# A change to a kernel

A Trainium2 kernel in Tile. Each change is traced through the code before it is run; then its result is given, and at the end why.

## The inputs

From the reference program:

~~~python
D_MODEL = 1024
BATCH = 1
SEQ = 2048
DEPTH = 1
MIX_WIDTH = D_MODEL
ATT_WIDTH = MIX_WIDTH // 2
RWKV_WIDTH = MIX_WIDTH - ATT_WIDTH
HD_ATT = 64
H_ATT = ATT_WIDTH // HD_ATT
HD_RWKV = 64
H_RWKV = RWKV_WIDTH // HD_RWKV
Q_LORA = 256
KV_LATENT = 128
IDX_HEADS = 8
IDX_DIM = 64
TOPK_MAX = 256
Q_BLOCK = 128
NUM_BUCKETS = 32
MAX_DISTANCE = 128
DECAY_LORA = 64
AAA_LORA = 64
GATE_LORA = 160
GN_EPS = 64e-5
ATT_COLS = Q_LORA + KV_LATENT + IDX_DIM + IDX_HEADS
RWKV_COLS = 3 * RWKV_WIDTH + DECAY_LORA + AAA_LORA + GATE_LORA
IN_COLS = ATT_COLS + RWKV_COLS
D_FF = -(-8 * D_MODEL // 768) * 256
NORM_EPS = 1e-6
kernel_name = "hybrid_dsa_rwkv7_sandwich_adaln"
~~~

The reference program's inputs, by name, type and shape:

~~~text
x: float32 [1, 2048, 1024]
c: float32 [1, 1024]
rel_bias: float32 [32, 8]
ada_w: float32 [1, 1024, 6144]
ada_b: float32 [1, 6144]
mix_pre_norm: float32 [1, 1024]
mix_post_norm: float32 [1, 1024]
ffn_pre_norm: float32 [1, 1024]
ffn_post_norm: float32 [1, 1024]
w_in: float32 [1, 1024, 2280]
q_norm: float32 [1, 256]
w_uq: float32 [1, 256, 8, 64]
w_idx_q: float32 [1, 256, 8, 64]
kv_norm: float32 [1, 128]
idx_k_norm: float32 [1, 64]
w_uk: float32 [1, 8, 128, 64]
w_uv: float32 [1, 8, 128, 64]
mu_shift: float32 [1, 1824]
w0: float32 [1, 512]
w_decay_up: float32 [1, 64, 512]
a0: float32 [1, 512]
w_aaa_up: float32 [1, 64, 512]
w_gate_up: float32 [1, 160, 512]
k_k: float32 [1, 512]
k_a: float32 [1, 512]
r_k: float32 [1, 8, 64]
ln_x_gain: float32 [1, 512]
ln_x_bias: float32 [1, 512]
w_out: float32 [1, 1024, 1024]
w_ffn_gate: float32 [1, 1024, 2816]
w_ffn_up: float32 [1, 1024, 2816]
w_ffn_down: float32 [1, 2816, 1024]
~~~

## The kernel

This version passes the check below. Parts that the changes do not touch are left out, as marked.

~~~python
import math
from contextlib import ExitStack
import concourse.bass as bass
import concourse.tile as tile
from concourse import mybir
F32 = mybir.dt.float32
F32R = mybir.dt.float32r
BF = mybir.dt.bfloat16
I32 = mybir.dt.int32
AF = mybir.ActivationFunctionType
OP = mybir.AluOpType
AX = mybir.AxisListType
PSUM = bass.MemoryType.PSUM
DRAM = bass.MemoryType.DRAM
P = 128
T = 2048
NB = T // P
G = 512
NG = T // G
D = 1024
DK = D // P
H = 8
# ... lines 23 to 25 left out
KV = 128
# ... lines 27 to 33 left out
def f32(ap):
    return ap.bitcast(F32)
# ... lines 36 to 45 left out
    e.ident = c.tile([P, P], F32, name="ident")
    nc.vector.tensor_scalar(e.ident, jp, 0.0, None, op0=OP.is_equal)
# ... lines 48 to 60 left out
def mm3(nc, out, lh, ll, rh, rl, first, last, more=False):
# ... lines 62 to 70 left out
C = 64
NC = T // C
GC = G // C
DECAY = math.exp(-0.5)
def modulations(e, pool, ps_, row_, d):
    nc = e.nc
    for part, gain, row in ((4, d.ffn_pre, None), (3, None, None), (2, d.mix_post, d.gm), (5, d.ffn_post, d.gf)):
# ... lines 78 to 85 left out
        for n in range(2):
            o = part * D + n * G
            acc = pool.tile([P, G], F32, name="acc", bufs=1)
            wts = []
            for k in range(DK + 1):
                if k < DK:
                    wts.append(pool.tile([P, G], F32, name="wada", bufs=2))
# ... lines 93 to 118 left out
def phase_in(e, c_in, ada_w, ada_b, x, w_in, pre_gain, q_norm, kv_norm, idx_k_norm,
# ... lines 120 to 122 left out
    lo, hi = slice(0, 64), slice(64, 128)
    with ExitStack() as ctx:
        pool = ctx.enter_context(tc.tile_pool(name="a", bufs=2, reuse_waits="tile"))
        psum = ctx.enter_context(tc.tile_pool(name="a_ps", bufs=6, space=PSUM, reuse_waits="tile"))
# ... lines 127 to 129 left out
        def ps_():
            return psum.tile([P, G], F32, name="mm", bufs=7)
# ... lines 132 to 140 left out
        hs = {}
        def prep(g):
# ... lines 143 to 159 left out
            def turn(k):
                hh = pool.tile([P, G], F32R, name="hh", bufs=9)
                hl = pool.tile([P, G], F32R, name="hl", bufs=9)
                tp = ps_()
# ... lines 164 to 178 left out
        def rows(k):
            wr = pool.tile([P, D], F32, name="wr", bufs=3)
            ks = slice(k * P, (k + 1) * P)
# ... lines 182 to 188 left out
        def modulation(q):
            acc = tmp().rearrange("p (a n) -> p a n", a=2)
# ... lines 191 to 202 left out
            qs = slice(2 * q, 2 * q + 2)
# ... lines 204 to 288 left out
        ps = ps_()
# ... lines 290 to 294 left out
        strict = cst([64, 64], "strict")
        nc.gpsimd.memset(strict, 1.0)
        nc.gpsimd.affine_select(strict, strict, pattern=[[1, 64]], compare_op=OP.is_gt, fill=0.0, base=0, channel_multiplier=-1)
# ... lines 298 to 321 left out
        def split(i):
# ... lines 323 to 336 left out
            ready.append((wh, wl))
        def product(g, b):
            if g == 0 and b in HEAD:
                return heads[HEAD.index(b)]
            wh, wl = ready.pop(0)
            M = sum(n for _, n in BLOCKS[b])
            v = lambda t, k: t[:, k * P:k * P + M]
            ps = ps_()
            for k, (hh, hl) in enumerate(hs[g]):
                mm3(nc, ps[:M], v(wh, k), v(wl, k), hh, hl, k == 0, k == DK - 1)
            return ps
        def shift(ps, j, rows, out):
            t2 = tmp(w=G + 1)
            nc.vector.tensor_copy(t2[rows, 0:1], edge[rows, j:j + 1])
            nc.scalar.activation(t2[rows, 1:], ps[rows], AF.Copy, scale=mu[rows, j:j + 1])
            nc.vector.tensor_copy(edge[rows, j:j + 1], t2[rows, G:G + 1])
            nc.vector.scalar_tensor_tensor(out[rows], ps[rows], omu[rows, j:j + 1], t2[rows, 0:G], op0=OP.mult, op1=OP.add)
        stat = psum.tile([NS, G], F32, name="st", bufs=1)
        def total(i, sq, first=False, last=False):
            n = sq.shape[0]
            nc.tensor.matmul(stat, pick[:n, i, :], sq, start=first, stop=last)
        def spread(cols, rh, rl):
            rb = ps_()[0:cols.stop - cols.start]
# ... lines 360 to 362 left out
        def halves(t, name, bufs):
            h, l = (pool.tile([P, G], F32R, name=name, bufs=bufs) for _ in range(2))
# ... lines 365 to 367 left out
        def job(g, b, st):
            gsl = slice(g * G, (g + 1) * G)
            if b in ("iq", "q", "k"):
                wh, wl = ready.pop(0)
                src = st["ckvs"] if b == "k" else st["cqs"]
                outs = []
                for m in range(4):
                    ps = ps_()
                    for k, (sh, sl) in enumerate(src):
                        ws = slice(k * 512 + m * P, k * 512 + (m + 1) * P)
                        mm3(nc, ps, wh[:, ws], wl[:, ws], sh, sl, k == 0, k == len(src) - 1)
                    out = {"iq": d.iqT, "q": d.qT, "k": d.kT}[b]
                    s = 0.125 if b == "q" else 1.0
                    t = pool.tile([P, D], F32, name="xt", bufs=4).rearrange("p (i t) -> p i t", i=2)
                    h, l = (t[:, i].bitcast(F32R) for i in range(2))
                    nc.scalar.activation(h, ps, AF.Copy, scale=s)
                    nc.vector.scalar_tensor_tensor(l, ps, s, f32(h), op0=OP.mult, op1=OP.subtract)
                    nc.sync.dma_start(out[:, m * P:(m + 1) * P, gsl].rearrange("i p t -> p i t"), t)
                return
            ps = product(g, b)
            if b < 3:
                t = pool.tile([P, G], F32, name=f"cq{b}", bufs=1)
                st["cq", b] = t
                nc.scalar.activation(t, ps, AF.Copy)
                sq = tmp()
                nc.vector.tensor_tensor(sq, t, t, op=OP.mult)
# ... lines 394 to 396 left out
                if b == 1:
                    nc.vector.tensor_tensor(sq, sq, st.pop("sq"), op=OP.add)
                yield
                total(3 + b, sq, first=b == 1)
            elif b == 3:
                t = pool.tile([P, G], F32, name="ik", bufs=1)
# ... lines 403 to 409 stand in the diff
                shift(ps, 14, th3, g2)
                nc.scalar.activation(g2[th3], g2[th3], AF.Tanh, scale=0.5)
                nc.vector.tensor_scalar(g2[th3], g2[th3], 0.5, 0.5, op0=OP.mult, op1=OP.add)
                st["gd2"] = x2 = pool.tile([P, G], F32R, name="gd2", bufs=1)
                nc.scalar.activation(x2[th3], g2[th3], AF.Copy)
# ... lines 415 to 417 left out
                total(6, sq[lo])
            elif b == 16:
# ... lines 420 to 422 left out
                nc.scalar.activation(t[lo], t[lo], AF.Tanh)
                for s, o, n in ((lo, hi, "xd"), (hi, lo, "xa")):
# ... lines 425 to 427 left out
            elif b == 17:
# ... lines 429 to 434 left out
            elif 8 <= b < 12:
# ... lines 436 to 440 left out
                nc.scalar.activation(sq, k, AF.Square, scale=kkc[:, m:m + 1])
                yield
                yield
                total(m, sq, last=m == 3)
# ... lines 445 to 466 left out
            elif 4 <= b < 8:
                m = b - 4
                ms = slice(m * P, (m + 1) * P)
# ... lines 470 to 476 left out
                RA = pool.tile([P, GC, 2 * C], F32, name="RA", bufs=1)
                BK = pool.tile([P, GC, 2 * C], F32, name="BK", bufs=1)
                sg, ta = tmp(), tmp()
                for s, n, up, dst, bias in ((lo, "xd", up_d, sg, w0h), (hi, "xa", up_a, ta, a0h)):
                    ps = ps_()
                    nc.tensor.matmul(ps, up[:, ms], st[n], start=True, stop=False)
                    nc.tensor.matmul(ps, up_l[s, ms], st[n][s], start=False, stop=True)
                    nc.scalar.activation(dst, ps, AF.Tanh, scale=0.5, bias=bias[:, mc])
                rb = spread(ms, *st["rn"])
# ... lines 486 to 490 left out
                dec = pool.tile([P, GC, C + 1], F32, name="dec", bufs=1)
# ... lines 492 to 494 left out
                for i, s in enumerate((lo, hi)):
                    nc.scalar.activation(e.pc[:, 2 * m + i, g * GC:(g + 1) * GC], dec[s, :, C], AF.Copy)
# ... lines 497 to 499 left out
                nc.gpsimd.tensor_tensor(RA[:, :, 0:C], ck(r), dec[:, :, 1:], op=OP.mult)
                nc.gpsimd.tensor_tensor(BK[:, :, C:], ck(k), ck(L), op=OP.mult)
                nc.vector.scalar_tensor_tensor(RA[:, :, C:], ck(kkn), -1.0, dec[:, :, 0:C], op0=OP.mult, op1=OP.mult)
                nc.vector.scalar_tensor_tensor(ta, ta, 1.0, kkn, op0=OP.add, op1=OP.mult)
                nc.vector.scalar_tensor_tensor(BK[:, :, 0:C], ck(ta), 0.5, ck(L), op0=OP.mult, op1=OP.mult)
                yield
                nc.sync.dma_start(d.bk[g][lo, m], BK[lo])
                nc.sync.dma_start(d.rav[g][lo, m, :, 0:2 * C], RA[lo])
                for i in range(2):
                    nc.sync.dma_start(d.bk[g][hi, m, :, i * C:(i + 1) * C], BK[hi, :, (1 - i) * C:(2 - i) * C])
# ... lines 510 to 520 stand in the diff
                    nc.sync.dma_start(d.sysA[g][half, hs].rearrange("h c s t -> s (h c) t"),
                                      A[h, :, :, h].rearrange("s i c t -> s (i c) t"))
                nc.sync.dma_start(d.sysB[g][hs].rearrange("h c s t -> s (h c) t"),
                                  A[0:32, :, :, 32:64].rearrange("s i c t -> s (i c) t"))
            else:
                m = b - 12
                ms = slice(m * P, (m + 1) * P)
# ... lines 528 to 533 left out
                ps = ps_()
# ... lines 535 to 537 left out
                for s, o in ((lo, 2 * C), (hi, C)):
                    nc.sync.dma_start(d.rav[g][s, m, :, o:o + C], vc[s].rearrange("p (c t) -> p c t", t=C))
                pg = ps_()
                mm3(nc, pg, wgh[:, ms], wgl[:, ms], *st["gd"], True, False)
                nc.tensor.matmul(pg, wg2[0:96, ms], st["gd2"][0:96], start=False, stop=True)
# ... lines 543 to 545 left out
                ps = ps_()
# ... lines 547 to 550 left out
        side = []
# ... lines 552 to 554 left out
        def poke(a):
            r = next(a, StopIteration)
            more.discard(a)
            if r is StopIteration:
                side.remove(a)
            elif r:
# ... lines 561 to 573 left out
        for i, (g, b) in enumerate(jobs):
# ... lines 575 to 594 left out
            if g > 0 and b == order[0]:
                side.append(inverse(e, ipool, ps_, g - 1, d, pool.tile([P, 2 * D], F32, name="sys", bufs=1)))
# ... lines 597 to 611 left out
def inverse(e, pool, ps_, g, d, wide):
# ... lines 613 to 631 left out
    inv = d.inv[g]
    for half in range(2):
        hs = slice(half * 32, half * 32 + 32)
# ... lines 635 to 637 left out
        X1 = pool.tile([32, 2 * GC, 32], F32, name="X1", bufs=1)
# ... lines 639 to 645 left out
        X2 = pool.tile([P, 4, 32], F32, name="X2", bufs=1)
# ... lines 647 to 657 left out
    for p in range(NP + 1):
# ... lines 659 to 664 left out
        if p < NP:
            ps = ps4()
            for x in range(4):
                nc.tensor.transpose(ps[:, x, 0:32], x1[:, 4 * x:4 * x + 4, :], e.ident[0:32, 0:32])
# ... lines 669 to 674 left out
        if p > 0:
            hs = slice(2 * p - 2, 2 * p)
            for q in range(4):
                nc.sync.dma_start(inv[hs, :, 0:32, 32:64].rearrange("h (a q) s t -> q s (h a) t", q=4)[q], XO[q * 32:q * 32 + 32])
        if p < NP:
# ... lines 680 to 684 left out
            for x in range(4):
                nc.vector.tensor_tensor(CB[:, x], ps[:, x, None, 0:32].to_broadcast([P, 4, 32]), e.b32, op=OP.mult)
# ... lines 687 to 689 left out
def key_chunks(n):
    out = []
    while n > 640:
        out.append(512)
# ... lines 694 to 697 left out
def key_groups(n, most):
    out = [[]]
    for c in key_chunks(n):
        if len(out[-1]) == most or (out[-1] and out[-1][-1] != 512):
            out.append([])
# ... lines 703 to 709 stand in the diff
UN = max(len(u) for u in UNITS)
SPANS = (0.371, 0.754, 0.902, 1.062, 1.128, 1.075, 0.315, 0.286)
UW = max(sum(b + 1 for b in u) for u in UNITS) * P
def rank_rows():
    import numpy as np
    from statistics import NormalDist
    nd = NormalDist()
    out = np.zeros((P, 4, NB - 2), np.float32)
    for i, b in enumerate(b for u in UNITS for b in u):
# ... lines 719 to 726 left out
def select_steps(e, pool, psum, ps_, ranks, rel_bias, onehot, d):
    nc = e.nc
    lo, hi = slice(0, 64), slice(64, 128)
    K = float(TOPK)
    out = []
    def at(u, pos, f, *a):
        out.append((ends[u] + (ends[u + 1] - ends[u]) * pos, len(out), lambda: f(*a)))
    ends = [sum(SPANS[:i]) / sum(SPANS) for i in range(len(SPANS) + 1)]
    first = {u: sum(len(v) for v in UNITS[:i]) for i, u in enumerate(UNITS)}
# ... lines 736 to 742 stand in the diff
    v32, u32, t32 = (pool.tile([P, 32], F32, name=n, bufs=1) for n in ("v32", "u32", "t32"))
    row = pool.tile([1, 4, 2 * UN], F32, name="row", bufs=1)
    def start():
        raw = pool.tile([P, UW], F32, name="acc", bufs=3)[:, 0:T]
# ... lines 747 to 754 stand in the diff
            gsl = slice(g * G, (g + 1) * G)
# ... lines 756 to 764 stand in the diff
        i8 = pool.tile([P, 8], I32, name="i8", bufs=1)
        nc.gpsimd.iota(i8, pattern=[[1, 8]], base=0, channel_multiplier=0)
        nc.vector.tensor_copy(iota8, i8)
        nc.vector.memset(v32, 0.0)
        nc.vector.memset(u32, 0.0)
        t = junk()
        wide = f32(t)[32:64, 256:]
        st["oh"], st["rb"] = wide[:, 0:384], wide[:, 384:384 + H]
        nc.sync.dma_start(st["oh"], onehot)
        nc.sync.dma_start(st["rb"], rel_bias)
        cmb = t[:, 0:4 * P].rearrange("p (i t) -> p i t", i=2)
        nc.vector.memset(cmb[:, 0, P:], BIG)
        nc.vector.memset(cmb[:, 1, 0:P], 0.0)
        nc.vector.tensor_copy(cmb[:, 0, 0:P], cm)
        nc.vector.tensor_copy(cmb[:, 1, P:], cm)
        for i in range(2):
            nc.sync.dma_start(d.mask[i][:, 0:2 * P], cmb[:, i, :])
# ... lines 782 to 788 stand in the diff
    def space(bs):
        a = pool.tile([P, UW], F32, name="acc", bufs=3)
        o = 0
        for b in bs:
# ... lines 793 to 820 stand in the diff
        return pool.tile([P, T], BF, name="ajunk", bufs=1)
    def moments(bs, j):
        b = bs[j]
        if j == 0:
            st[bs] = {"s1": small("s1"), "s2": small("s2"), "n": len(bs)}
        s = st[bs]
        W = (b + 1) * P
        v = accs[b][:, 0:W - P:moment_step(W)]
        n = v.shape[1]
        nc.scalar.activation(junk()[:, 0:n], v, AF.Copy, accum_out=s["s1"][:, j:j + 1])
        nc.scalar.activation(junk()[:, 0:n], v, AF.Square, accum_out=s["s2"][:, j:j + 1])
# ... lines 832 to 846 left out
        inv, tn = small("inv")[:, 0:n], small("tn", bufs=3)[:, 0:n]
        most, least = small("most")[:, 0:n], small("least")[:, 0:n]
        nc.vector.tensor_tensor(inv, v, dn, op=OP.mult)
        nc.vector.tensor_tensor(v, v, z, op=OP.mult)
        nc.vector.scalar_tensor_tensor(tn, s1, -1.0, v, op0=OP.mult, op1=OP.subtract)
        nc.vector.tensor_scalar(most, inv, 2.0, None, op0=OP.mult)
        nc.vector.tensor_scalar(least, inv, 1.0 / 6.0, None, op0=OP.mult)
        s.update(inv=inv, most=most, least=least, tn=tn, f=None, half=half)
    def count(bs, j):
# ... lines 856 to 859 left out
        nc.scalar.activation(junk()[:, 0:W], accs[b], AF.Sign, bias=s["tn"][:, j:j + 1], accum_out=s["sg"][:, j:j + 1])
    def move(bs):
# ... lines 862 to 881 left out
        if k < SEARCH:
# ... lines 883 to 887 left out
            now = small("now")[:, 0:n]
# ... lines 889 to 952 left out
    def mask(bs, j):
# ... lines 954 to 965 left out
    def repair(bs, j):
# ... lines 967 to 969 left out
        eq = pool.tile([P, T], BF, name="ajunk", bufs=1)[:, 0:W]
# ... lines 971 to 981 left out
        with e.tc.If(nc.vector.value_load(s["go"][0:1, m:m + 1])):
# ... lines 983 to 994 left out
            with e.tc.If(nc.vector.value_load(go[0:1, 0:1])):
# ... lines 996 to 1009 left out
                mask(bs, j)
# ... lines 1011 to 1019 left out
        at(0, 0.6 + 0.04 * h, bias, h)
    for u, bs in enumerate(UNITS):
        steps = [(space, bs)]
        pieces = []
        for b in bs:
            o = 0
# ... lines 1026 to 1042 stand in the diff
        for j in range(nb):
            at(u + 1, 0.005 * j, moments, bs, j)
        at(u + 1, 0.04, guess, bs)
        at(u + 1, 0.06, guess2, bs)
        for i in range(SEARCH):
# ... lines 1048 to 1056 left out
        for j in range(nb):
            at(u + 2, fn * (0.7 + 0.25 * j / nb), mask, bs, j)
# ... lines 1059 to 1066 left out
def merge(main, side, done=0.9):
    n, m = len(main), len(side)
    j = 0
    for i, f in enumerate(main):
        while j < m and j * n * done <= i * m:
            side[j]()
            j += 1
        f()
    for f in side[j:]:
        f()
def phase_att(e, w_uv, d):
    tc, nc = e.tc, e.nc
    with ExitStack() as ctx:
        pool = ctx.enter_context(tc.tile_pool(name="at", bufs=1, reuse_waits="tile"))
        psum = ctx.enter_context(tc.tile_pool(name="at_ps", bufs=2, space=PSUM, reuse_waits="tile"))
        lo, hi = slice(0, 64), slice(64, 128)
        cth = pool.tile([P, NB, P], F32R, name="cth")
        ctl = pool.tile([P, NB, P], F32R, name="ctl")
        ks = pool.tile([P, H, T], F32R, name="ks")
        toep = pool.tile([P, H, 2 * P], F32, name="toep")
        wv = pool.tile([P, H, 64], F32, name="wv")
        def keys(g):
            gsl = slice(g * G, (g + 1) * G)
            def latent():
                cr = pool.tile([P, G], F32, name="ckr")
                nc.sync.dma_start(cr, d.ckv[:, gsl])
                tp = psum.tile([P, G], F32, name="pt", bufs=3)
# ... lines 1094 to 1105 left out
        B = {}
        def block(b):
# ... lines 1108 to 1121 left out
            sums = pool.tile([P, 2, H], F32, name="sums", bufs=2)
            if W <= T // 2:
                nc.vector.memset(sums[:, 1, :], 0.0)
            ysb = pool.tile([P, 512], F32, name="ysb")
            B[b] = qh, ql, mk, nb, sums, ysb
        probs = {}
        def logits(b, hg):
            W = (b + 1) * P
            near = max(W - 2 * P, 0)
            steps = []
            def piece(h, i, o, pieces):
                if h == 0 and i == 0 and b != ORDER[0]:
                    block(b)
                qh, ql, mk, nb, sums, ysb = B[b]
# ... lines 1136 to 1139 left out
                sp = psum.tile([P, 2 * G], F32, name="s")
# ... lines 1141 to 1153 left out
            def exps(h):
                prs, mx, nx = probs[b, h]
                sums = B[b][4]
# ... lines 1157 to 1161 left out
            for h in range(hg * 4, hg * 4 + 4):
# ... lines 1163 to 1166 left out
                last = steps[-1]
                steps[-1] = lambda last=last, h=h: (last(), exps(h))
            return steps
        def values(b, hg):
            st = {}
            def step(kb):
                if kb == 0:
                    st["o"] = psum.tile([P, G], F32, name="o", bufs=1)
                tp = psum.tile([P, G], F32, name="pt", bufs=3)
# ... lines 1176 to 1192 left out
            def project():
                sums, ysb = B[b][4:]
# ... lines 1195 to 1205 left out
            def turn():
                ysb = B.pop(b)[5]
                tp = psum.tile([P, G], F32, name="pt", bufs=3)
# ... lines 1209 to 1233 left out
        done, late = 0, []
        for i, (b, hg) in enumerate(units):
            nxt, made = prep.pop(b, []) if hg == 0 else [], 0
# ... lines 1237 to 1241 left out
            if i == 0:
# ... lines 1243 to 1245 left out
                nxt = nxt[:a] + nxt[a + 4:]
            if b >= 6:
                nxt = [f for i, f in enumerate(nxt) for f in [f] + [lambda: next(mods, None)] * (i % 2 > 0)]
            steps, after = values(b, hg)
            merge(steps[:1] + late[:1] + steps[1:2] + late[1:] + steps[2:], nxt)
            late = after
        for f in late:
            f()
        for _ in mods:
# ... lines 1255 to 1267 left out
def scan_steps(e, pool, psum, d):
    tc, nc = e.tc, e.nc
    lo, hi = slice(0, 64), slice(64, 128)
    AHEAD = 3
# ... lines 1272 to 1276 left out
    mask = cst([P, P], "amask")
# ... lines 1278 to 1289 left out
    NZ = AHEAD
# ... lines 1291 to 1296 left out
    for i in range(2):
# ... lines 1298 to 1302 left out
        nc.vector.tensor_copy(z[lo, :, 0:C], e.ident[lo, None, 0:64].to_broadcast([64, H, 64]))
        IRs.append(z)
    pairs, ATs, As, Qs, Ys = {}, {}, {}, {}, {}
    def ps_():
        return psum.tile([P, 4, P], F32, name="wk", bufs=4)
    def queue(p):
        return nc.sync if p else nc.scalar
    def load(p):
        g, o = p * 2 // GC, p * 2 % GC
        BK = pool.tile([P, 4, 2, 2 * C], F32, name="BK", bufs=2)
        ARV = pool.tile([P, 4, 2, 3 * C], F32, name="ARV", bufs=2)
        queue(p).dma_start(BK, d.bk[g][:, :, o:o + 2, :])
        queue(p).dma_start(ARV, d.rav[g][:, :, o:o + 2, :])
        pairs[p] = {"BK": BK, "ARV": ARV}
    def load_t(p):
        g, o = p * 2 // GC, p * 2 % GC
# ... lines 1319 to 1325 left out
    def load_r(x):
        for i, s in enumerate((lo, hi)):
            nc.sync.dma_start(IRs[x % 2][lo, i::2, C:], d.rav[x // GC][s, :, x % GC, 0:C])
    def load_y(p):
        g, o = p * 2 // GC, p * 2 % GC * C
# ... lines 1331 to 1335 left out
    def turn(x):
        ARV, c = pairs[x // 2]["ARV"], x % 2
        ps = ps_()
        for m in range(4):
            nc.tensor.transpose(ps[:, m, :], ARV[:, m, c, C:], e.ident)
        ph = ps.rearrange("p m (r x) -> p m r x", r=2)
# ... lines 1342 to 1360 stand in the diff
        for m in range(4):
            nc.tensor.transpose(ps[:, m, :], BK[:, m, c, :], e.ident)
        nc.scalar.activation(ATs[x][:, :, 0:C], ps.rearrange("p m (r x) -> p (m r) x", r=2), AF.Copy)
    def first(x):
        Z, Aa = Zs[x % NZ], As.pop(x)
        ps = ps_()
        for m in range(4):
            for i, (s, o) in enumerate(((lo, hi), (hi, lo))):
                nc.tensor.matmul(ps[s, m, 0:64], Aa[o, 2 * m + i, :], Z[o, m, 2 * i, 64:128], start=True, stop=True)
        nc.scalar.activation(Z[:, :, 1, 64:128], ps[:, :, 0:64], AF.Copy)
    def apply(x):
        Z, TT, c = Zs[x % NZ], TTs[x // 2 % 2], x % 2
        ps = ps_()
        for m in range(4):
            nc.tensor.matmul(ps[:, m, :], TT[:, c, m, :], Z[:, m, 1, :], start=True, stop=True)
        nc.scalar.activation(Z[lo, :, 0, :], ps[lo], AF.Copy)
        nc.scalar.activation(Z[hi, :, 2, :], ps[hi], AF.Copy)
    def transition(x, u):
        Z, AT, IR = Zs[x % NZ], ATs[x], IRs[x % 2]
        if u == 0:
            Qs[x] = pool.tile([P, H, P], F32, name="Q", bufs=2)
        hs = slice(4 * u, 4 * u + 4)
        ps = ps_()
        for j in range(4):
            h = 4 * u + j
            nc.tensor.matmul(ps[:, j, :], Z[:, h // 2, h % 2 * 2, :], AT[:, h, :], start=True, stop=True)
        nc.vector.tensor_tensor(Qs[x][:, hs, :], ps, IR[:, hs, :], op=OP.add)
        if u:
            del ATs[x]
    def advance(x):
        p, c = x // 2, x % 2
        if c == 0:
            Ys[p] = (pool.tile([P, 2, H, 64], F32, name="ysb", bufs=2), pool.tile([P, 2, H], F32, name="var", bufs=2))
        ysb, var = Ys[p]
        Q, sn, so = Qs.pop(x), S[(x + 1) % 2], S[x % 2]
        ps = psum.tile([P, H, 64], F32, name="st", bufs=1)
        for h in range(H):
# ... lines 1398 to 1408 stand in the diff
        nc.vector.reciprocal(var[hi], var[hi])
        yv = ysb.rearrange("p c h x -> p (c h) x")
        nc.gpsimd.tensor_tensor(yv[hi], yv[hi],
                                var.rearrange("p c h -> p (c h)")[hi, :, None].to_broadcast([64, 2 * H, 64]), op=OP.mult)
        yield
        bv, gt = pairs.pop(p)["y"]
        ps = ps_()
        for m in range(4):
            for c in range(2):
                nc.tensor.transpose(ps[:, m, c * C:(c + 1) * C], ysb[hi, c, 2 * m:2 * m + 2, :], e.ident[hi, 64:128])
        nc.vector.tensor_tensor(gt, ps, gt, op=OP.mult)
# ... lines 1420 to 1428 left out
    for t in range(-AHEAD - 2, NC + 3):
        steps = []
        add = lambda f, *a: steps.append(lambda: f(*a))
# ... lines 1432 to 1437 left out
            if x < 0:
                add(load_t, 0)
        if t % 2 == 1 and 0 < (t + 3) // 2 < NP:
            add(load_t, (t + 3) // 2)
        if 0 <= t + 2 < NC:
# ... lines 1443 to 1453 stand in the diff
                add(transition, t + 1, u)
            if u == 0 and new:
                add(first, x)
        if 0 <= t + 2 < NC:
            add(apply, t + 2)
# ... lines 1459 to 1463 left out
            add(gen, ("end", (t - 3) // 2), None)
        ticks.append(steps)
    return ticks
def phase_scan(e, ranks, rel_bias, onehot, ipool, d):
    with ExitStack() as ctx:
        pool = ctx.enter_context(e.tc.tile_pool(name="rw", bufs=1, reuse_waits="tile"))
        spool = ctx.enter_context(e.tc.tile_pool(name="ix", bufs=1, reuse_waits="tile"))
        psum = ctx.enter_context(e.tc.tile_pool(name="rw_ps", bufs=4, space=PSUM, reuse_waits="tile"))
        side = select_steps(e, spool, psum, lambda: psum.tile([P, G], F32, name="aux", bufs=1), ranks,
                            rel_bias, onehot, d)
        main = [f for steps in scan_steps(e, pool, psum, d) for f in steps]
        j = 0
        for i, f in enumerate(main):
            while i > 0 and j < len(side) and side[j][0] * len(main) <= i:
                side[j][1]()
                j += 1
            f()
            if i == 1:
                last = inverse(e, ipool, lambda: psum.tile([P, G], F32, name="aux", bufs=1), NG - 1, d,
                               spool.tile([P, T], F32, name="xm", bufs=1))
            if i % 8 == 7 and i > 30:
                next(last, None)
        for x in side[j:]:
            x[1]()
def phase_out(e, x, w_out, raw, after, d):
    tc, nc = e.tc, e.nc
    with ExitStack() as ctx:
        pool = ctx.enter_context(tc.tile_pool(name="op", bufs=2, reuse_waits="tile"))
        psum = ctx.enter_context(tc.tile_pool(name="op_ps", bufs=6, space=PSUM, reuse_waits="tile"))
        def turned():
            return psum.tile([P, G], F32, name="ot", bufs=2)
# ... lines 1495 to 1497 left out
        def weights(k):
            wr = raw()
            nc.sync.dma_start(wr, w_out[k * P:(k + 1) * P, :])
            nc.scalar.activation(woh[:, k, :], wr, AF.Copy)
            eng = nc.vector if k % 2 else nc.gpsimd
            eng.tensor_tensor(wol[:, k, :], wr, f32(woh[:, k, :]), op=OP.subtract)
        def rows(b):
# ... lines 1505 to 1515 left out
        def finish(b, ps, xt):
            mix = pool.tile([P, D], F32, name="mix")
            s2, ss = pool.tile([P, 2], F32, name="os2"), pool.tile([P, 1], F32, name="oss")
            for n in range(2):
                nsl = slice(n * G, (n + 1) * G)
                junk = pool.tile([P, G], BF, name="ojunk", bufs=1)
                nc.scalar.activation(junk, ps[n], AF.Square, accum_out=s2[:, n:n + 1])
# ... lines 1523 to 1532 left out
        def out():
            return [psum.tile([P, G], F32, name="om") for _ in range(2)]
        ys = [rows(0)]
        gm = pool.tile([P, D], F32, name="gm", bufs=1)
        ps = [out(), out()]
# ... lines 1538 to 1561 left out
KH = DK // 2
# ... lines 1563 to 1565 left out
def phase_ffn(e, x, w_out, w_gate, w_up, w_down, scf, shf, out, d):
    tc, nc = e.tc, e.nc
    with ExitStack() as ctx:
# ... lines 1569 to 1574 left out
        def prep(g):
# ... lines 1576 to 1589 left out
            def turn(k, ps_):
                tp = ps_()
# ... lines 1592 to 1611 left out
        def sums(s, k, keep=False):
# ... lines 1613 to 1629 left out
        STEPS = [(q, i) for q in ("A11", "A12", "S2", "S1", "S3", "S4", "A22") for i in range(FH)]
# ... lines 1631 to 1671 left out
        psum = ctx.enter_context(tc.tile_pool(name="ff_ps", bufs=8, space=PSUM, reuse_waits="tile"))
        for n in ("T2", "B22", "T3", "T4"):
            R[n] = [pool.tile([P, 2, G], F32R, name=f"h{n}_{k}", bufs=1) for k in range(KH)]
        def bank():
            return psum.tile([P, G], F32, name="b", bufs=8)
# ... lines 1677 to 1705 left out
        def multiply(s, f, q, t):
# ... lines 1707 to 1711 left out
            for k in range(KH):
                ks = slice(k * P, (k + 1) * P)
# ... lines 1714 to 1836 left out
        def last(s, n, ts):
# ... lines 1838 to 1841 left out
        ENDS = 2
        for s in range(NG // SUP):
# ... lines 1844 to 1849 left out
            steps = [(2, lambda s=s, i=i: down(s, i), lambda t, s=s, i=i: reduce_(s, i, t), (s, i)) for i in range(len(STEPS) - ENDS)]
# ... lines 1851 to 1857 left out
        nxt, held = 0, 0
# ... lines 1859 to 1864 left out
        side = {}
# ... lines 1866 to 1876 left out
        for s in range(1, NG // SUP):
            steps = [lambda s=s, i=i, k=k: plain(s, i, k) for i in range(2) for k in range(KH)]
            steps += [lambda s=s, k=k: sums(s, k) for k in range(KH)]
            for i, f in enumerate(steps):
                side.setdefault((s - 1, 5 + 4 * i), []).append(f)
# ... lines 1882 to 1887 left out
        for i, (n, _, run, key) in enumerate(items):
# ... lines 1889 to 1892 left out
            run(made.pop(i))
# ... lines 1894 to 1899 left out
            for f in side.pop(key, []):
                f()
        assert not later and not side
def hybrid(tc, x, c, rel_bias, ada_w, ada_b, mix_pre_norm, mix_post_norm, ffn_pre_norm, ffn_post_norm,
           w_in, q_norm, w_uq, w_idx_q, kv_norm, idx_k_norm, w_uk, w_uv, mu_shift, w0, w_decay_up, a0, w_aaa_up,
           w_gate_up, k_k, k_a, r_k, ln_x_gain, ln_x_bias, w_out, w_ffn_gate, w_ffn_up, w_ffn_down, buckets, ranks, out):
# ... lines 1906 to 1913 left out
    with ExitStack() as ctx:
        e = setup(tc, ctx)
        e.pc = e.consts.tile([64, H, NC], F32, name="pc")
        dp = ctx.enter_context(tc.tile_pool(name="dram", bufs=1, space=DRAM))
        d = Env()
# ... lines 1919 to 1925 stand in the diff
                         ("inv", [H, GC, C, C])):
            setattr(d, n, [dram(f"{n}{g}", shape) for g in range(NG)])
        d.mask = [dram(f"mask{b}", [P, max(b + 1, 2) * P], BF) for b in range(NB)]
        d.toep = dram("toep", [H, P, 384])
        d.yT = dram("yT", [D, T])
        d.hT = [dram(f"hT{g}", [DK, P, G]) for g in range(NG)]
        LEFT = ("A11", "A12", "A22", "S1", "S2", "S3", "S4")
        d.act = [{(q, i): dram(f"act{s}_{q}_{i}", [P, G]) for q in LEFT for i in range(FH)} for s in range(NG // SUP)]
        d.hS = {(n, k): dram(f"h{n}_{k}", [P, G]) for n in ("T2", "T3", "T4") for k in range(KH)}
        d.dT = [[dram(f"dT{i}_{j}", [P, 2, G]) for j in range(2)] for i in range(FH)]
        d.x1 = [dram(f"x1_{b}", [P, D]) for b in range(NB)]
        d.gm, d.gf = dram("gm", [P, D]), dram("gf", [P, D])
        with tc.tile_pool(name="inv", bufs=1, reuse_waits="tile") as ipool:
            e.BD = ipool.tile([P, 4, 4, 32], F32, name="BD")
            nc.gpsimd.memset(e.BD, 0.0)
            phase_in(e, c, ada_w, ada_b, x, w_in, mix_pre_norm, q_norm, kv_norm, idx_k_norm, w_idx_q, w_uq, w_uk, mu_shift, w0, w_decay_up, a0, w_aaa_up, w_gate_up,
                     k_k, k_a, r_k, ln_x_gain, ln_x_bias, ipool, d)
            phase_scan(e, ranks, rel_bias, buckets, ipool, d)
        phase_att(e, w_uv, d)
        phase_ffn(e, x, w_out, w_ffn_gate, w_ffn_up, w_ffn_down, e.scf, e.shf, out, d)
_INS = ['x', 'c', 'rel_bias', 'ada_w', 'ada_b', 'mix_pre_norm', 'mix_post_norm', 'ffn_pre_norm', 'ffn_post_norm',
# ... lines 1947 to 1949 left out
def kernel(**inputs):
# ... lines 1951 to 1957 left out
    for name in _INS:
        a = _np.ascontiguousarray(inputs[name])
        arrays[f"in_{name}_dram"] = a
        args.append(nc.dram_tensor(f"in_{name}_dram", a.shape, _mybir.dt.from_np(a.dtype), kind="ExternalInput").ap())
    for name, a in (("buckets", bucket_rows()), ("ranks", rank_rows())):
        arrays[f"in_{name}_dram"] = a
        args.append(nc.dram_tensor(f"in_{name}_dram", a.shape, _mybir.dt.from_np(a.dtype), kind="ExternalInput").ap())
    args.append(nc.dram_tensor("out_0_dram", (1, T, D), F32, kind="ExternalOutput").ap())
# ... lines 1966 to 1969 left out
~~~

## The check

Each version is built for the chip and then run in the instruction-level simulator with its race detector on. The run must end, and the outputs must be finite and agree with the reference within bounds. A version can fail by a data race, a semaphore race, a deadlock, NaN or inf, wrong values, a read of memory that it has not written, or a refusal by the build. The simulator fills memory that was never written with NaN and refuses most reads of bytes that still belong to an earlier tile. Tile gives a tile its slot at its first write; tiles of one tag take their slots in the order in which the code first writes them, while other ready work may be reordered; a deadlock over slots is found when the kernel is built.

## Change 1, to the kernel above

~~~diff
--- before.py
+++ after.py
@@ -403,7 +403,8 @@
                 st["ik"] = t
                 nc.scalar.activation(t[lo], ps[lo], AF.Copy)
                 nc.scalar.activation(t[96:104], ps[96:104], AF.Copy)
-                nc.sync.dma_start(d.iwT[:, gsl], t[96:104])
+                nc.sync.dma_start(d.iw[g * 16:(g + 1) * 16].rearrange("b h t -> h b t"),
+                                  t[96:104].rearrange("h (b t) -> h b t", t=32))
                 sq = tmp()
                 nc.vector.tensor_tensor(sq[lo], t[lo], t[lo], op=OP.mult)
                 g2 = tmp()
@@ -510,11 +511,12 @@
                     nc.sync.dma_start(d.rav[g][hi, m, :, 2 * i * C:(2 * i + 1) * C], RA[hi, :, i * C:(i + 1) * C])
                 yield
                 A = pool.tile([64, 2, GC, C], F32, name="A", bufs=1)
-                for i, s in enumerate((lo, hi)):
-                    ps = ps_()[lo].rearrange("s (c t) -> s c t", c=GC)
-                    for c in range(GC):
-                        nc.tensor.matmul(ps[:, c, :], BK[s, c, 0:C], RA[s, c, C:], start=True, stop=True)
-                    nc.vector.tensor_tensor(A[:, i], ps, strict[:, None, :].to_broadcast([64, GC, C]), op=OP.mult)
+                ps = [ps_()[lo].rearrange("s (c t) -> s c t", c=GC) for _ in range(2)]
+                for c in range(GC):
+                    for i, s in enumerate((lo, hi)):
+                        nc.tensor.matmul(ps[i][:, c, :], BK[s, c, 0:C], RA[s, c, C:], start=True, stop=True)
+                for i in range(2):
+                    nc.vector.tensor_tensor(A[:, i], ps[i], strict[:, None, :].to_broadcast([64, GC, C]), op=OP.mult)
                 hs = slice(2 * m, 2 * m + 2)
                 for half in range(2):
                     h = slice(half * 32, half * 32 + 32)
@@ -703,7 +705,6 @@
         out[-1].append(c)
     return out
 SEARCH = 5
-BESIDE = 2
 LEAD = 3
 RANK = 252.0
 UNITS = ((15, 10), (14, 11), (13, 12), (9, 8, 7), (6, 5, 4, 3, 2))
@@ -736,7 +737,8 @@
     cm = pool.tile([P, P], F32, name="cm", bufs=1)
     ikh = pool.tile([P, T], F32R, name="ikh", bufs=1)
     ikl = pool.tile([P, T], F32R, name="ikl", bufs=1)
-    iww = pool.tile([P, NB, H], F32, name="iww", bufs=1)
+    wcol = pool.tile([P, P], F32, name="wcol", bufs=1)
+    same = pool.tile([P, 32], F32, name="same", bufs=1)
     rk = pool.tile([P, 4, NB - 2], F32, name="ranks", bufs=1)
     iota8 = pool.tile([P, 8], F32, name="iota8", bufs=1)
     con = pool.tile([P, 1], F32, name="con", bufs=1)
@@ -747,8 +749,11 @@
         for s in (lo, hi):
             nc.scalar.dma_start(raw[s], d.ik)
         wide = pool.tile([P, T], F32, name="xm", bufs=1)
-        iwr = wide[0:H]
-        nc.scalar.dma_start(iwr, d.iwT)
+        iwr = wide[:, 0:P]
+        nc.scalar.dma_start(iwr, d.iw.rearrange("b (a h) t -> (b a) (h t)", a=2))
+        nc.vector.tensor_tensor(same, e.ident[:, 0:32], e.ident[:, 32:64], op=OP.add)
+        for q in (2, 3):
+            nc.vector.tensor_tensor(same, same, e.ident[:, 32 * q:32 * q + 32], op=OP.add)
         nc.gpsimd.memset(cm, 0.0)
         nc.gpsimd.affine_select(cm, cm, pattern=[[-1, P]], compare_op=OP.is_ge, fill=BIG, base=0, channel_multiplier=1)
         for g in range(NG):
@@ -756,9 +761,8 @@
             nc.scalar.activation(ikh[:, gsl], raw[:, gsl], AF.Copy)
             nc.gpsimd.tensor_tensor(ikl[:, gsl], raw[:, gsl], f32(ikh[:, gsl]), op=OP.subtract)
         tp = ps_()
-        for b in range(NB):
-            nc.tensor.transpose(tp[:, b * H:(b + 1) * H], iwr[:, b * P:(b + 1) * P], e.ident[0:H, 0:H])
-        nc.vector.tensor_scalar(iww.rearrange("p a h -> p (a h)"), tp[:, 0:NB * H], float(8 ** -0.5 * 64 ** -0.5), None, op0=OP.mult)
+        nc.tensor.transpose(tp[:, 0:P], iwr, e.ident)
+        nc.vector.tensor_scalar(wcol, tp[:, 0:P], float(8 ** -0.5 * 64 ** -0.5), None, op0=OP.mult)
     def others():
         nc.sync.dma_start(rk, ranks)
         nc.vector.memset(con, 0.5)
@@ -782,7 +786,7 @@
     def bias(h):
         ps = ps_()[:, 0:384]
         nc.tensor.matmul(ps, st["rb"][:, h:h + 1].to_broadcast([32, P]), st["oh"], start=True, stop=True)
-        t = pool.tile([P, G], F32, name="relu", bufs=3)[:, 0:384]
+        t = pool.tile([P, G], F32, name="relu", bufs=6)[:, 0:384]
         nc.scalar.activation(t, ps, AF.Copy)
         nc.sync.dma_start(d.toep[h], t)
     accs, qs, st = {}, {}, {}
@@ -793,28 +797,37 @@
             accs[b] = a[:, o:o + (b + 1) * P]
             o += (b + 1) * P
     def queries(b):
-        q = pool.tile([P, H, P], F32R, name="iqs", bufs=2)
+        q = pool.tile([P, 4, H, 32], F32R, name="iqs", bufs=2)
         for i, s in enumerate((lo, hi)):
-            nc.sync.dma_start(f32(q[s]), d.iqT[i, :, b * P:(b + 1) * P].rearrange("(h x) t -> x h t", h=H))
+            nc.sync.dma_start(f32(q[s]), d.iqT[i, :, b * P:(b + 1) * P].rearrange("(h x) (j t) -> x j h t", h=H, t=32))
         qs[b] = q
-    def score(b, h, o, n):
-        acc = accs[b]
+    relus, wts, sums = {}, {}, {}
+    def score(b, o, n, a, j):
         sp = psum.tile([P, G], F32, name="sc", bufs=2)
         ks = slice(o, o + n)
-        nc.tensor.matmul(sp[:, 0:n], qs[b][:, h, :], ikh[:, ks], start=True, stop=False)
-        nc.tensor.matmul(sp[:, 0:n], qs[b][:, h, :], ikl[:, ks], start=False, stop=True)
-        w = iww[:, b, h:h + 1]
-        r = pool.tile([P, G], F32, name="relu2", bufs=2) if h < BESIDE else pool.tile([P, G], F32, name="relu", bufs=3)
+        q = qs[b][:, j, 4 * a:4 * a + 4, :].rearrange("p h t -> p (h t)")
+        nc.tensor.matmul(sp[:, 0:n], q, ikh[:, ks], start=True, stop=False)
+        nc.tensor.matmul(sp[:, 0:n], q, ikl[:, ks], start=False, stop=True)
+        r = relus[b, o, a, j] = pool.tile([P, G], F32, name="relu", bufs=6)
         nc.scalar.activation(r[:, 0:n], sp[:, 0:n], AF.Relu)
-        if h == 0:
-            nc.gpsimd.tensor_tensor(acc[:, ks], r[:, 0:n], w.to_broadcast([P, n]), op=OP.mult)
-        elif h < BESIDE:
-            nc.gpsimd.tensor_tensor(r[:, 0:n], r[:, 0:n], w.to_broadcast([P, n]), op=OP.mult)
-            nc.gpsimd.tensor_tensor(acc[:, ks], r[:, 0:n], acc[:, ks], op=OP.add)
-        else:
-            nc.vector.scalar_tensor_tensor(acc[:, ks], r[:, 0:n], w, acc[:, ks], op0=OP.mult, op1=OP.add)
-        if h == H - 1 and o + n == (b + 1) * P:
-            nc.vector.tensor_tensor(acc[:, o + n - P:o + n], acc[:, o + n - P:o + n], cm, op=OP.add)
+    def weights(b):
+        wts[b] = w = pool.tile([P, 4, 2, 32], F32, name="wts", bufs=1)
+        nc.vector.tensor_tensor(w.rearrange("p j a t -> p (j a) t"), wcol[:, 8 * b:8 * b + 8, None].to_broadcast([P, 8, 32]),
+                                same[:, None, :].to_broadcast([P, 8, 32]), op=OP.mult)
+    def total(b, o, n, a):
+        if a == 0:
+            sums[b, o] = ps_()
+        ps, acc = sums[b, o], accs[b]
+        for j in range(4):
+            nc.tensor.matmul(ps[32 * j:32 * j + 32, 0:n], wts[b][:, j, a, :], relus.pop((b, o, a, j))[:, 0:n],
+                             start=a == 0, stop=a == 1)
+        if a == 0:
+            return
+        m = n - P if o + n == (b + 1) * P else n
+        if m:
+            nc.vector.tensor_copy(acc[:, o:o + m], ps[:, 0:m])
+        if m < n:
+            nc.vector.tensor_tensor(acc[:, o + m:o + n], ps[:, m:n], cm, op=OP.add)
     def small(name, n=UN, bufs=2):
         return pool.tile([P, n], F32, name=name, bufs=bufs)
     def junk():
@@ -1026,17 +1039,20 @@
             for n in key_chunks((b + 1) * P):
                 pieces.append((b, o, n))
                 o += n
-        asked = 0
-        for i in range(-1, len(pieces)):
-            while asked < len(bs) and bs[asked] in {b for b, o, n in pieces[max(i, 0):i + 1 + LEAD]}:
+        asked, late = 0, None
+        for i, (b, o, n) in enumerate(pieces):
+            while asked < len(bs) and bs[asked] in {x[0] for x in pieces[i:i + 1 + LEAD]}:
                 steps.append((queries, bs[asked]))
                 asked += 1
-            now = [(score, pieces[i][0], h, *pieces[i][1:]) for h in range(BESIDE, H)] if i >= 0 else []
-            nxt = [(score, pieces[i + 1][0], h, *pieces[i + 1][1:]) for h in range(BESIDE)] if i + 1 < len(pieces) else []
-            for j in range(max(len(now), len(nxt))):
-                steps += now[j:j + 1]
-                if j % 3 == 0 or not now:
-                    steps += nxt[j // 3:j // 3 + 1] if now else nxt[j:j + 1]
+            for a in range(2):
+                for j in range(4):
+                    steps.append((score, b, o, n, a, j))
+                    if j == 1 and late:
+                        steps.append(late)
+                    if j == 1 and a == 0 and o == 0:
+                        steps.append((weights, b))
+                late = total, b, o, n, a
+        steps.append(late)
         for i, x in enumerate(steps):
             at(u, 0.97 * i / len(steps), *x)
         nb = len(bs)
@@ -1342,19 +1358,19 @@
         z = Zs[x % NZ].rearrange("p m y (q x) -> p m (y q) x", q=2)
         nc.scalar.activation(z[hi, :, 1:3, :], ph[hi], AF.Copy)
         nc.scalar.activation(z[lo, :, 2:6:3, :], ph[lo], AF.Copy)
-    def products(x, u):
+    def products(x):
         BK, ARV, c = pairs[x // 2]["BK"], pairs[x // 2]["ARV"], x % 2
-        if u == 0:
-            ATs[x] = pool.tile([P, H, 2 * C], F32, name="AT", bufs=NZ)
-            As[x] = pool.tile([P, H, C], F32, name="Aa", bufs=2)
-        hs = (lo, hi)[u]
-        ps = ps_()
+        ATs[x] = pool.tile([P, H, 2 * C], F32, name="AT", bufs=NZ)
+        As[x] = pool.tile([P, H, C], F32, name="Aa", bufs=2)
+        ps = ps_(), ps_()
         for j in range(4):
-            ra = ARV[hs, j, c, :].rearrange("p (y x) -> p y x", y=3)[:, 0:2 + u:1 + u, :]
-            nc.tensor.matmul(ps[:, j, :], BK[hs, j, c, :], ra, start=True, stop=True)
+            for u, hs in enumerate((lo, hi)):
+                ra = ARV[hs, j, c, :].rearrange("p (y x) -> p y x", y=3)[:, 0:2 + u:1 + u, :]
+                nc.tensor.matmul(ps[u][:, j, :], BK[hs, j, c, :], ra, start=True, stop=True)
         for a, (t, w) in enumerate(((ATs[x], slice(C, 2 * C)), (As[x], slice(0, C)))):
             ms = slice(a * C, (a + 1) * C)
-            nc.vector.tensor_tensor(t[:, u::2, w], ps[:, :, ms], mask[:, None, ms].to_broadcast([P, 4, C]), op=OP.mult)
+            for u in range(2):
+                nc.vector.tensor_tensor(t[:, u::2, w], ps[u][:, :, ms], mask[:, None, ms].to_broadcast([P, 4, C]), op=OP.mult)
     def turn_bk(x):
         BK, c = pairs[x // 2]["BK"], x % 2
         ps = ps_()
@@ -1398,11 +1414,11 @@
             nc.tensor.matmul(ps[:, h, :], Q[:, h, :], so[:, h, :], start=True, stop=True)
         nc.vector.tensor_tensor(sn[lo], ps[lo], e.pc[:, :, x:x + 1].to_broadcast([64, H, 64]), op=OP.mult)
         nc.scalar.activation(ysb[hi, c], ps[hi], AF.Copy)
-        y2 = pool.tile([P, H, 64], F32, name="y2", bufs=1)
-        nc.scalar.activation(y2[hi], ps[hi], AF.Square)
+        y2 = ysb[lo, c]
+        nc.scalar.activation(y2, ps[hi], AF.Square)
         for w in (32, 16, 8, 4, 2, 1):
-            dst = y2[hi, :, 0:w] if w > 1 else var[hi, c, :, None]
-            nc.gpsimd.tensor_tensor(dst, y2[hi, :, 0:w], y2[hi, :, w:2 * w], op=OP.add)
+            dst = y2[:, :, 0:w] if w > 1 else var[hi, c, :, None]
+            nc.gpsimd.tensor_tensor(dst, y2[:, :, 0:w], y2[:, :, w:2 * w], op=OP.add)
     def finish(p):
         ysb, var = Ys.pop(p)
         nc.scalar.activation(var[hi], var[hi], AF.Sqrt, scale=1.0 / 64, bias=gne[hi])
@@ -1443,11 +1459,10 @@
             add(load_r, t + 2)
         if new:
             add(turn, x)
-            add(products, x, 0)
+            add(products, x)
         if 0 <= t < NC:
             add(advance, t)
         if new:
-            add(products, x, 1)
             add(turn_bk, x)
         for u in range(2):
             if 0 <= t + 1 < NC:
@@ -1919,7 +1934,7 @@
         d.ada_w, d.ada_b, d.ffn_pre, d.mix_post, d.ffn_post = ada_w, ada_b, ffn_pre_norm, mix_post_norm, ffn_post_norm
         def dram(name, shape, dt=F32):
             return dp.tile(shape, dt, name=name)
-        d.ckv, d.ik, d.iwT = dram("ckv", [KV, T]), dram("ik", [64, T]), dram("iwT", [H, T])
+        d.ckv, d.ik, d.iw = dram("ckv", [KV, T]), dram("ik", [64, T]), dram("iw", [T // 32, H, 32])
         d.iqT, d.qT, d.kT = dram("iqT", [2, 512, T]), dram("qT", [2, 512, T]), dram("kT", [2, 512, T])
         for n, shape in (("bk", [P, 4, GC, 2 * C]), ("rav", [P, 4, GC, 3 * C]), ("bv", [P, 4, G]),
                          ("gate", [P, 4, G]), ("sysA", [2, H, GC, 32, 32]), ("sysB", [H, GC, 32, 32]),
~~~

### Trace

1. Hunks in order.
   - `job` b == 3: the store goes to `d.iw` [64, 8, 32] instead of `d.iwT`.
   - `job` 4 <= b < 8: two `mm` PSUM tiles are filled alternately, then masked into `A`.
   - `BESIDE` goes; `iww` becomes `wcol` [128, 128] and `same` [128, 32].
   - `start`: `iwr` is [128, 128], with one transpose.
   - `bias`: tag `relu` goes from bufs 3 to 6.
   - `queries`, `score`, `weights`, `total`: the head sum moves to TensorE. `total` keeps an `aux` tile (bufs=1) in `sums[b, o]`.
   - The step list places `late` totals between scores.
   - `products` fills two `wk` tiles. `advance` puts `y2` in `ysb[lo, c]`. `products` runs once, before `advance`.
   - The `iw` declaration changes.

2. Is `d.iw` indexed alike on both sides? For g=0 the store covers blocks 0..15, for g=3 blocks 48..63; `t[96:104]` splits into [8, 16, 32], matching "h b t". The load merges (b a) into 128 rows and (h t) into 128 columns with uniform strides 128 and 1. Row 2·blk+a, column 32h+t holds head 4a+h. After the transpose, `wcol[32h+t, 2·blk+a]`. With blk = 4b+j the column is 8b+2j+a, the (j a) order in `weights`. For b=15, j=3, a=1 this is 127, the last column. All bytes of `d.iw` are written by the four groups. Closed.

3. Is `same` right? It sums four 32-column slices of `e.ident`, giving 1 where p%32 equals the column. `wts[32h+t', j, a, t]` is therefore nonzero only at t'=t. `score` lays columns of q as (h t), so relu row 32h+t belongs to head 4a+h and query 32j+t. The matmul into rows 32j..32j+31 sums four heads; a=1 adds the rest. The values agree.

4. Do the `start=a == 0` flags wipe each other? The Trainium skill's PSUM page says `first_mm` clears bits on the bank and only the 32-partition quadrants written. Each j owns one quadrant, so j=1 leaves j=0's bits alone; a=1 then adds. This closes. `tensor_copy` and the `cm` add run on VectorE with one PSUM input, which is legal.

5. Can the paired row-half matmuls collide? In `products` the lo half writes `ps[0]` and the hi half `ps[1]`, separate tiles and so separate banks. The same holds for `A`. The printed PSUM tags of the scan are wk 4, st 1, sc 2, aux 1: eight banks. `y2 = ysb[lo, c]` is written by ScalarE before GpSimd folds it; the printed readers of `ysb` use `hi`. No fault found there.

6. Can holding `aux` across steps tie up slots? `ps_` in `select_steps` is tag `aux`, bufs=1. `total` takes it at a=0 and last reads it at a=1. In between, another step may ask for `aux`: `bias` does, through `ps = ps_()[:, 0:384]`, and is placed by `at(0, 0.6 + 0.04 * h, bias, h)` in unit 0, the same unit as the scores of blocks 15 and 10.

7. Unit 0's list by hand. `key_chunks(2048)` appends 512 three times and leaves 512; 1408 gives 512, 512 and leaves 384. The tail of that function is left out; one piece for each remainder gives seven pieces. Steps: space 0, queries(15) 1; piece 0 scores 2, 3, weights 4, scores 5, 6, 7, 8, total a=0 at 9, scores 10, 11. Piece 1: queries(10) at 12, scores 13, 14, total a=1 of piece 0 at 15. Continuing, piece 4 (block 10, o=0): scores 43, 44, total of piece 3 at 45, weights 46, scores 47 to 50, its a=0 total at 51, scores a=1 j=2 at 52 and j=3 at 53. Piece 5: scores 54, 55, then piece 4's a=1 total at 56. The last total is 74, so the length is 1+2+56+14+2 = 75.

8. Step i sits at 0.97·i/75 = 0.012933·i. `bias` h=0 at 0.60 is index 46.4, h=1 49.5, h=2 at 0.68 is 52.6, h=3 55.7, h=4 58.8, h=5 at 0.80 is 61.9, h=6 64.9, h=7 68.0. The sort of `out` is left out, but each entry carries position and counter, and `phase_scan` consumes `side` by position, so position order is the reading used.

9. Follow h=2, between steps 52 and 53. Step 51 has written X, the `aux` tile of piece 4. `bias` asks for Y, the next `aux` tile; its first write needs X released. X is released after step 56, whose j=3 matmul reads the relu of step 53. That relu is a tile of tag `relu`. `bias` also takes `t = pool.tile([P, G], F32, name="relu", bufs=6)`, first written by the Copy that reads Y. In code order `t` is written before the relu of step 53.

10. Does reordering close this? Step 56's matmul may pass Y's matmul as ready work, but it is not ready without step 53's relu. Tiles of one tag are first written in code order, so step 53's relu must follow `t`. Chain: `t` waits on Y, Y on X, X on step 56, step 56 on step 53's relu, that relu on `t`. It is a cycle, and six `relu` slots do not break it since order, not count, binds.

11. Other landings. h=5 at 61.9 falls right after piece 5's a=0 total at 61 and before its scores at 62 and 63: the same cycle. h=3 at 55.7 falls after all relus of piece 4, so it only waits. `inverse` also shares `aux`, but the printed lines give it no `relu` tile.

12. The old code took `aux` and finished with it inside `bias`, and scores used `sc` and SBUF only, so no such hold existed. The layout and flag suspicions closed; the remaining finding is the slot cycle at `bias` h=2, met while building on the stated ordering rule. Left-out lines for the sort and the chunk tails carry some doubt. The forecast is a deadlock over `aux` and `relu`.

Verdict before the run: it deadlocks (chance of passing: 22 in 100).

### Result

The version deadlocked.

~~~text
DeadlockException: Deadlock detected!
Tile atlow_10257 (needed by I-10258, InstMemset from kernel.py::906) is waiting for a slot of tag 'atlow' (without tag= or offset=, a tile's tag is its name) of pool 'ix' (bufs=2); all of that tag's slots are held by atlow_7706, atlow_8713.
Tile athigh_10264 (needed by I-10265, InstMemset from kernel.py::906) is waiting for a slot of tag 'athigh' (without tag= or offset=, a tile's tag is its name) of pool 'ix' (bufs=2); all of that tag's slots are held by athigh_7713, athigh_8720.
Tile ajunk_7530 (needed by I-7531, InstActivation from kernel.py::843) is waiting for a slot of tag 'ajunk' (without tag= or offset=, a tile's tag is its name) of pool 'ix' (bufs=1); all of that tag's slots are held by ajunk_7218.
Tile wts_7595 (needed by I-7596, InstTensorTensor from kernel.py::815) is waiting for a slot of tag 'wts' (without tag= or offset=, a tile's tag is its name) of pool 'ix' (bufs=1); all of that tag's slots are held by wts_7273.
Tile iqs_7685 (needed by I-7686, InstDMACopy from kernel.py::802) is waiting for a slot of tag 'iqs' (without tag= or offset=, a tile's tag is its name) of pool 'ix' (bufs=2); all of that tag's slots are held by iqs_7010, iqs_7539.
Tile aux_7338 (needed by I-7339, InstMatmult from kernel.py::788) is waiting for a slot of tag 'aux' (without tag= or offset=, a tile's tag is its name) of pool 'rw_ps' (bufs=1); all of that tag's slots are held by aux_7312.
Tile sc_7359 (needed by I-7360, InstMatmult from kernel.py::809) is waiting for a slot of tag 'sc' (without tag= or offset=, a tile's tag is its name) of pool 'rw_ps' (bufs=2); all of that tag's slots are held by sc_7343, sc_7348.
Tile X1_11795 (needed by I-11796, InstDMACopy from kernel.py::641) is waiting for a slot of tag 'X1' (without tag= or offset=, a tile's tag is its name) of pool 'inv' (bufs=1); all of that tag's slots are held by X1_11636.
[cut]
~~~

## Trying a fix

Steps 9 and 10 found this: aux_7338 at line 788, the matmul of `bias`, waits on aux_7312, held open by `total`, whose release needs a relu tile ordered after the one `bias` takes. The message is cut. `bias` needs PSUM outside that hold.

~~~diff
--- before.py
+++ after.py
@@ -785,5 +785,5 @@
             nc.sync.dma_start(d.mask[i][:, 0:2 * P], cmb[:, i, :])
     def bias(h):
-        ps = ps_()[:, 0:384]
+        ps = psum.tile([P, G], F32, name="sc", bufs=2)[:, 0:384]
         nc.tensor.matmul(ps, st["rb"][:, h:h + 1].to_broadcast([32, P]), st["oh"], start=True, stop=True)
         t = pool.tile([P, G], F32, name="relu", bufs=6)[:, 0:384]
~~~

With an `sc` tile, `bias` no longer waits on the open sum. Its `relu` tile waits at most on totals whose relus come earlier in code, so the cycle is gone. The PSUM count stays at eight banks and SBUF does not grow. `inverse` still shares `aux`, but takes no printed `relu` or `sc` tile. The remaining risk is a left-out `aux` user in the search or repair steps, or a fault that the deadlock hid. Chance of passing: 76 in 100.

The patched version was refused by the build.

~~~text
ValueError: Unable to balance aps with more than 3 dims for APs iqs_6928 and iqT_82 with shapes [64, 32, 1, 32] and [64, 4, 8, 32]; aps [[1024, 64], [32, 32], [1, 1], [1, 32]] and [[2048, 64], [32, 4], [131072, 8], [1, 32]]
  Generated at kernel.py:802
  line 1981, in kernel: with _tile.TileContext(nc) as tc:
~~~

### A second try, on top of the first

The first try's cause holds: its deadlock no longer shows, and another fault that it hid does. The build now refuses the DMA of `queries` at line 802. Change 1 laid `iqs` out as [128, 4, H, 32] and loads each half by "(h x) (j t) -> x j h t". The source then walks four dimensions, [2048, 64], [32, 4], [131072, 8] and [1, 32]: x, j, h and t. None folds, since h steps 64 * 2048 and j only 32, and the message allows at most 3. The tile's row is contiguous, so only the source stands in the way. A repair can fix one dimension per DMA. Fixing j leaves [64, 8, 32] on the source, keeps the `iqs` layout that `score` needs, and takes four DMAs per half instead of eight. The other printed reordered DMAs of the change, on `d.iw`, need at most three dimensions.

~~~diff
--- before.py
+++ after.py
@@ -800,5 +800,7 @@
         q = pool.tile([P, 4, H, 32], F32R, name="iqs", bufs=2)
         for i, s in enumerate((lo, hi)):
-            nc.sync.dma_start(f32(q[s]), d.iqT[i, :, b * P:(b + 1) * P].rearrange("(h x) (j t) -> x j h t", h=H, t=32))
+            for j in range(4):
+                o = b * P + 32 * j
+                nc.sync.dma_start(f32(q[s, j]), d.iqT[i, :, o:o + 32].rearrange("(h x) t -> x h t", h=H))
         qs[b] = q
     relus, wts, sums = {}, {}, {}
~~~

Each DMA now has a source of x, h and t, three dimensions, against 256 contiguous elements per partition in the tile. The four values of j and the two halves cover all of `iqs` once, with the same values as before. Slots and space do not change. Eight DMAs per block replace two. What remains is a fault that only the run can show, in the new head sum, the paired matmuls or the fold in `ysb[lo, c]`; all three agreed with the code in the trace. Chance of passing: 83 in 100.

The patched version passed the check.

The run passes with both patches together; the patched version was not run on a chip. It confirms that moving `bias` to `sc` and splitting the load by j suffice together. The first hunk was also built without the second, and there the refusal took the place of the deadlock; the second was not tried alone. The patch cures both faults and keeps the new head sum and `iqs` layout. In return `bias` now shares the two `sc` slots with the scores, and the load of `iqs` takes eight DMAs per block. `inverse` still shares `aux`; no printed line closes a cycle there.

## Why change 1 failed

The deciding rule of the deadlock is that tiles of one tag are first written in code order, as the check states; here it binds the `relu` tiles, while the one slot of `aux` stays held until the open sum's last use. Before the change, `bias` finished with its `aux` tile inside one call and the scores used `sc` and SBUF, so no open sum could meet it.

The run after the first try bore this out and let a second fault show. The build can balance a DMA's two access patterns only up to three dimensions, as its refusal states; adjacent dimensions fold only where their steps meet. The earlier load of `iqs` kept all 128 queries of a block as one contiguous run, so its source needed x, h and t alone.

On a chip. The build stops while the instructions are being ordered, so no program exists and nothing reaches a chip.

The trace in hindsight. The forecast of a deadlock was right. Steps 9 and 10 decided it, and the recount of unit 0 in steps 7 and 8 holds: 75 steps, with h=2 at 52.6 between the scores at 52 and 53.

Steps 7 and 8 rested on left-out lines, the tail of `key_chunks` and the sort of `out`. The message fits both. That the waiting `bias` is h=2 is likely, since the message prints no h.

The second landing, h=5 in step 11, is gone in the patched version, as no `bias` takes an `aux` tile. The trace followed the new query layout into the matmul in step 3 but did not count the dimensions of the DMA that fills it, so the refusal at line 802 was not foreseen.

To carry over. When a change holds a tile of a one-slot tag open across scheduled steps, list every other user of that tag placed between its opening and release. Check whether such a user also takes a tile, under a second tag, that must be written before one the release needs. When it also reorders a layout, count the dimensions that each DMA is left with after folding.
